# A change to a kernel

A Trainium2 kernel in Tile for eight cores. Each change is traced through the code before it is run; then its result is given, and at the end why.

## The inputs

From the reference program:

~~~python
D_MODEL = 1024
BATCH = 1
SEQ = 2048
DEPTH = 1
CHUNK = 64
POOL_WIDTH = D_MODEL // 2
POOL_GROUPS = 4
POOL_GROUP_DIM = POOL_WIDTH // POOL_GROUPS
POOL_WINDOWS = (2, 4, 8, 16)
CONV_WIDTH = D_MODEL // 2
CONV_K = 31
D_FF = 4 * D_MODEL
IN_COLS = POOL_WIDTH + 2 * CONV_WIDTH + 2 * D_MODEL
EPS = 1e-6
kernel_name = "hybrid_pool_conformer_conv_gated_block"
_drawn_inputs = setup_float32
def setup_float32(seed: int = 0) -> dict:
    key = jax.random.key(0)
    ks = jax.random.split(key, 20)
    L, D = DEPTH, D_MODEL
    nrm = lambda k, shape, fan_in: jax.random.normal(k, shape, jnp.float32) * (fan_in ** -0.5)
    gain = lambda k, shape: 1.0 + 0.05 * jax.random.normal(k, shape, jnp.float32)
    return {
        "x": jax.random.normal(ks[0], (BATCH, SEQ, D), jnp.float32),
        "norm_mix_pre": gain(ks[1], (L, D)),
        "w_in": nrm(ks[2], (L, D, IN_COLS), D),
        "pool_w": nrm(ks[3], (L, POOL_GROUPS, POOL_GROUP_DIM, POOL_GROUP_DIM), POOL_GROUP_DIM),
        "pool_scale": gain(ks[4], (L, POOL_WIDTH)),
        "w_pool_out": nrm(ks[5], (L, POOL_WIDTH, D), POOL_WIDTH),
        "conv_w": nrm(ks[6], (L, CONV_K, CONV_WIDTH), CONV_K),
        "conv_b": 0.02 * jax.random.normal(ks[7], (L, CONV_WIDTH), jnp.float32),
        "conv_ln_g": gain(ks[8], (L, CONV_WIDTH)),
        "conv_ln_b": 0.02 * jax.random.normal(ks[9], (L, CONV_WIDTH), jnp.float32),
        "w_conv_out": nrm(ks[10], (L, CONV_WIDTH, D), CONV_WIDTH),
        "w_o": nrm(ks[11], (L, D, D), D),
        "norm_mix_post": gain(ks[12], (L, D)),
        "norm_mlp_pre": gain(ks[13], (L, D)),
        "w_up": nrm(ks[14], (L, D, D_FF), D),
        "w_down": nrm(ks[15], (L, D_FF, D), D_FF),
        "norm_mlp_post": gain(ks[16], (L, D)),
    }
def setup_float32(seed=0):
    import zlib
    import numpy as np
    out = dict(_drawn_inputs(seed))
    spreads = {}
    factors = {'conv_b': 3.583, 'conv_ln_b': 6.818}
    for name, (base, spread) in spreads.items():
        noise = np.random.default_rng([zlib.crc32(name.encode()), seed]).standard_normal(out[name].shape)
        drawn = base * np.exp(spread * noise) if base else spread * noise
        out[name] = __import__('jax').numpy.asarray(drawn.astype(out[name].dtype))
    for name, factor in factors.items():
        out[name] = (out[name] * factor).astype(out[name].dtype)
    return out
def setup_inputs():
    return {k: jnp.asarray(v).astype(jnp.bfloat16) for k, v in setup_float32(0).items()}
~~~

## The kernel

This version passes the check below.

~~~python
import contextlib
import numpy as np
import concourse.bass as bass
from concourse import mybir
from concourse.libnrt import PhysicalAddress, get_dma_mask_from_physical, logical_to_physical_core_id
BF = mybir.dt.bfloat16
F32 = mybir.dt.float32
ACT = mybir.ActivationFunctionType
ALU = mybir.AluOpType
D = 1024
S = 2048
R = 256
H = 32
HU = 16
RH = R + H
RU = R + HU
EPS = 1e-6
KB = 1024
VW = 284
def input_shard_spec():
    return {"x": (None, ("core_a", "core_b", "hbm"), None)}
def _consts():
    t = np.zeros((8, 128, 64), np.float32)
    for c in range(8):
        for g, w in enumerate((2, 4, 8, 16)):
            for i in range(16):
                t[c, :, g * 16 + i] = 1.0 / min(c * R + i + 1, w)
    return t
def _sums():
    p = np.arange(128)
    return (p[:, None] % 32 == p[None, :] % 32).astype(np.float32)
def kernel(tc, ins, outs):
    nc = tc.nc
    out = outs[0]
    x = ins["x"]
    pid_a = nc.scalar.partition_id()
    cst_d = nc.inline_tensor(_consts(), name="cst_tab")
    sum_d = nc.inline_tensor(_sums(), name="sum_tab")
    with contextlib.ExitStack() as ctx:
        cp = ctx.enter_context(tc.sbuf_pool(name="cp", bufs=1))
        sp = ctx.enter_context(tc.sbuf_pool(name="sp", bufs=2))
        E0 = 136 * KB
        SL = [8 * KB * i for i in range(13)]
        G0 = 104 * KB
        offs = {}
        def at(name, shape, dt_, off):
            offs[name] = off
            return cp.tile(shape, dt_, name=name, tag=name, offset=off)
        eoff = [E0]
        def seq(name, shape, dt_):
            n = mybir.dt.size(dt_)
            for d_ in shape[1:]:
                n *= d_
            t = at(name, shape, dt_, eoff[0])
            eoff[0] += (n + 31) // 32 * 32
            return t
        ps = ctx.enter_context(tc.psum_pool(name="ps", bufs=4))
        pn = ctx.enter_context(tc.psum_pool(name="pn", bufs=4))
        def pst(name, dt_=F32):
            return ps.tile([128, 512], dt_, name=name, tag="mm")
        def nat(name):
            return pn.tile([128, 512], F32, name=name, tag="nat")
        xa = seq("xa", [128, 2, D], BF)
        cst = seq("cst", [128, 64], F32)
        idf = seq("idf", [128, 128], F32)
        idb = seq("idb", [128, 128], BF)
        g1r = seq("g1r", [8, 128], BF)
        for i in range(2):
            for h in (0, 512):
                nc.sync.dma_start(out=xa[:, i, h:h + 512], in_=x[0, 128 * i:128 * i + 128, h:h + 512])
        nc.gpsimd.dma_start(out=g1r[:], in_=ins["norm_mix_pre"][0, :].rearrange("(r p) -> r p", p=128))
        nc.scalar.preload_act_table(ACT.Sigmoid)
        nc.gpsimd.memset(idb[:], 1.0)
        nc.gpsimd.affine_select(idb[:], idb[:], [[1, 128]], ALU.is_equal, 0.0, base=0, channel_multiplier=-1)
        cwr = seq("cwr", [128, 4, 32], BF)
        nc.gpsimd.memset(cwr[:], 0.0)
        w_in = ins["w_in"][0, :, :].rearrange("(k p) n -> p k n", p=128)
        def after(inst, prev):
            tc.add_manual_dep(inst.ins, prev.ins.name, mybir.DependencyInfo(mybir.DependencyClass.NoSync, mybir.DependencyReason.DATA), reason="order")
            return inst
        chain = []
        def big(t_ap, src, depth=2):
            d = nc.sync.dma_start(out=t_ap, in_=src)
            if len(chain) >= depth:
                tc.add_manual_dep(d.ins, chain[-depth], mybir.DependencyInfo(mybir.DependencyClass.Sync, mybir.DependencyReason.DATA), reason="load depth")
            chain.append(d.ins.name)
        def wload(src, k, n, nm, off, depth=2):
            t = at(nm, [128, k, n], BF, off)
            big(t[:], src, depth)
            return t
        wglu = []
        for c, cuts in ((1, (0, 1, 2, 4, 6, 8)), (0, (0, 2, 4, 6, 8))):
            t = at(f"wglu{c}", [128, 8, 512], BF, SL[c])
            for k0, k1 in zip(cuts, cuts[1:]):
                big(t[:, k0:k1, :], w_in[:, k0:k1, 512 + c * 512:1024 + c * 512], 6)
            wglu.append(t)
        wgate, wa = wglu
        cw = ins["conv_w"]
        for j in range(4):
            q0 = 1 if j == 0 else 0
            nc.sync.dma_start(out=cwr[16 * q0:128, j, :], in_=cw[0, 4 * q0 + j - 1:31:4, :].rearrange("q (G c) -> q G c", c=32))
        wpool = at("wpool", [128, 8, 512], BF, SL[2])
        for h in range(2):
            big(wpool[:, :, 256 * h:256 * h + 256], w_in[:, :, 256 * h:256 * h + 256], 5)
        vrow = seq("vrow", [24, 128], BF)
        for nm, r0, n in (("pool_scale", 0, 4), ("conv_b", 4, 4), ("conv_ln_g", 8, 4), ("conv_ln_b", 12, 4), ("norm_mlp_pre", 16, 8)):
            nc.sync.dma_start(out=vrow[r0:r0 + n, :], in_=ins[nm][0, :].rearrange("(r p) -> r p", p=128))
        wg = [wload(w_in[:, :, 1536 + 512 * i: 1536 + 512 * (i + 1)], 8, 512, f"wg{i}", SL[3 + i]) for i in range(2)]
        wg += [wload(w_in[:, :, 1536 + 512 * i: 1536 + 512 * (i + 1)], 8, 512, f"wg{i}", SL[3 + i]) for i in range(2, 4)]
        pw = seq("pw", [128, 4, 128], BF)
        nc.sync.dma_start(out=pw[:], in_=ins["pool_w"][0, :, :, :].rearrange("g c d -> c g d"))
        wpo = wload(ins["w_pool_out"][0, :, :].rearrange("(k p) n -> p k n", p=128), 4, 1024, "wpo", SL[7])
        wco = wload(ins["w_conv_out"][0, :, :].rearrange("(k p) n -> p k n", p=128), 4, 1024, "wco", SL[8])
        w_o = ins["w_o"][0, :, :].rearrange("(k p) n -> p k n", p=128)
        wo = [wload(w_o[:, 4 * i:4 * i + 4, :], 4, 1024, f"wo{i}", SL[9 + i]) for i in range(2)]
        w_up = ins["w_up"][0, :, :].rearrange("(k p) n -> p k n", p=128)
        def load_up(i):
            return wload(w_up[:, :, 512 * i:512 * (i + 1)], 8, 512, f"wup{i}", SL[(11, 0, 1, 2, 3, 4, 12, 5)[i]])
        wup = [load_up(0)]
        gpost = seq("gpost", [128, D], BF)
        nc.sync.dma_start(out=gpost[:], in_=ins["norm_mix_post"][0:1, :].to_broadcast([128, D]))
        ones = seq("ones", [128, 128], BF)
        nc.vector.memset(ones[:], 1.0)
        mhalf = seq("mhalf", [128, 2], F32)
        nc.vector.memset(mhalf[:], -0.5)
        epst = seq("epst", [128, 1], F32)
        nc.vector.memset(epst[:], EPS)
        warm = at("warm", [128, 512], BF, SL[12])
        nc.vector.memset(warm[:], 0.0)
        nc.vector.tensor_copy(idf[:], idb[:])
        eye = seq("eye", [128, 32], F32)
        nc.vector.tensor_tensor(eye[:], idf[:, 0:32], idf[:, 32:64], ALU.add)
        for b in (2, 3):
            leye = nc.vector.tensor_tensor(eye[:], eye[:], idf[:, 32 * b:32 * b + 32], ALU.add)
        hv = seq("hv", [128, 4, H], BF)
        hu = seq("hu", [128, 4, HU], F32)
        nc.vector.memset(hv[:], 0.0)
        nc.vector.memset(hu[:], 0.0)
        ROWS = ((0, 64), (64, 64), (128, 64), (192, 32), (224, 32))
        NG = len(ROWS)
        WID = [D * n // 128 for _, n in ROWS]
        goff = [128 * r0 for r0, _ in ROWS]
        everys = [at(f"every{i}", [128, 8, WID[i]], BF, G0 + goff[i]) for i in range(NG)]
        cc = ctx.enter_context(tc.collective(replica_groups=[list(range(8))], shared_outs=[t[:] for t in (hv, hu, *everys)], sems=2 + NG))
        def arms(engines):
            for arm in tc.SwitchCoreId(engines, n=256):
                rank = arm.logical % 8
                base = arm.logical - rank
                phys = [logical_to_physical_core_id(base + r, arm.node_id_4) for r in range(8)]
                yield arm, rank, phys
        def send(arm, phys, rank, to, dst, src, sem):
            pa = PhysicalAddress.from_phys(phys[to], node_id=arm.node_id_4)
            cc.remote_dma(dst, src, remote_sem=sem, pid=pa.pnc, routing_id=pa.rid, dma_engine_mask=get_dma_mask_from_physical(phys[rank], phys[to]))
        def count(phys, frm, to):
            return get_dma_mask_from_physical(phys[frm], phys[to]).bit_count()
        pw0 = pst("pwarm")
        for i in range(4):
            nc.tensor.matmul(pw0[:], lhsT=ones[:], rhs=warm[:], start=True, stop=True)
        def pow_half(dst, src, w):
            return nc.gpsimd.tensor_tensor(dst, src, mhalf[:src.shape[0], :w], ALU.pow)
        def small(nm):
            return sp.tile([128, 1], F32, name=nm, tag=nm)
        def mean_sq(sa, sb, nm, prev=None):
            ms = small(nm)
            f_ = nc.vector.tensor_scalar(sa[:], sa[:], 1.0 / D, EPS, ALU.mult, ALU.add)
            if prev:
                after(f_, prev)
            nc.vector.tensor_scalar(ms[:], sb[:], 1.0 / D, sa[:], ALU.mult, ALU.add)
            rs = sp.tile([128, 1], F32, name=nm + "r", tag=nm + "r")
            pow_half(rs[:], ms[:], 1)
            return rs
        def diag2(rs):
            hi = sp.tile([128, 128], BF, name="dfh", tag="dfh")
            lo = sp.tile([128, 128], BF, name="dfl", tag="dfl")
            nc.vector.tensor_scalar(hi[:], idb[:], rs, None, ALU.mult)
            nc.vector.scalar_tensor_tensor(lo[:], idf[:], rs, hi[:], ALU.mult, ALU.subtract)
            return hi, lo
        def spread(p, d2):
            f_ = nc.tensor.matmul(p, lhsT=ones[:], rhs=d2[0][:], start=True, stop=False)
            nc.tensor.matmul(p, lhsT=ones[:], rhs=d2[1][:], start=False, stop=True)
            return f_
        hT = seq("hT", [128, 8, R], BF)
        offM = eoff[0]
        eoff[0] += 4608
        offV = eoff[0]
        eoff[0] += 16 * KB + 1280
        jk = [at(f"jk{i}", [128, D], BF, offV + 2 * KB * i) for i in range(4)]
        g1T = seq("g1T", [128, 8], F32)
        sx = [[small(f"sx{i}{h}") for h in range(2)] for i in range(2)]
        def sumsq(i, dv=None, ac=None):
            d = nc.vector.tensor_tensor_reduce(jk[2 * i][:, :512], xa[:, i, :512], xa[:, i, :512], 1.0, 0.0, ALU.mult, ALU.add, sx[i][0][:])
            a = nc.scalar.activation(jk[2 * i + 1][:, :512], xa[:, i, 512:], ACT.Square, accum_out=sx[i][1][:])
            after(d, dv)
            if ac:
                after(a, ac)
        def rdiag(i):
            return diag2(mean_sq(sx[i][0], sx[i][1], f"n1{i}", dv)[:])
        sumsq(0, leye)
        pTs = [pn.tile([128, 2, R], BF, name="pT", tag="nat") for _ in range(4)]
        for i in range(2):
            for k in (0, 2, 1, 3, 4, 6, 5, 7):
                xt = nc.tensor.transpose(pTs[2 * (k // 4) + k % 2][:, k // 2 % 2, 128 * i:128 * i + 128], xa[:, i, k * 128:(k + 1) * 128], idb[:])
                if i == 0 and k == 7:
                    ptg = pst("ptg", BF)
                    after(nc.tensor.transpose(ptg[:, :8], g1r[:], idb[:8, :8]), xt)
                    nc.vector.tensor_copy(g1T[:], ptg[:, :8])
        for k in range(0, 8, 2):
            dv = nc.vector.tensor_scalar(hT[:, k, :], pTs[2 * (k // 4)][:, k // 2 % 2, :], g1T[:, k:k + 1], None, ALU.mult)
            ac = nc.scalar.activation(hT[:, k + 1, :], pTs[2 * (k // 4) + 1][:, k // 2 % 2, :], ACT.Copy, scale=g1T[:, k + 1:k + 2])
        sumsq(1, dv, ac)
        dfx = [rdiag(0), rdiag(1)]
        def mm(p, w, rhs, nk):
            for k in range(nk):
                nc.tensor.matmul(p, lhsT=w(k), rhs=rhs(k), start=(k == 0), stop=(k == nk - 1))
        v = seq("v", [128, 4, RH], BF)
        vs = seq("vs", [128, 4, R], BF)
        bc1 = seq("bc1", [128, R], F32)
        def scaled(p):
            t = sp.tile([128, R], F32, name="rl", tag="f1k", bufs=5)
            nc.vector.tensor_tensor(t[:], p[:, :R], bc1[:], ALU.mult)
            return t
        pgs = [pst("pg") for _ in range(4)]
        for k in range(8):
            for ct in range(4):
                lg = nc.tensor.matmul(pgs[ct][:, :R], lhsT=wgate[:, k, ct * 128:ct * 128 + 128], rhs=hT[:, k, :], start=(k == 0), stop=(k == 7))
        pas = {}
        def glu_a(c0, ks):
            if ks[0] == 0:
                pas[c0], pas[c0 + 1] = nat("pa"), nat("pa")
            for k in ks:
                for c_ in (c0, c0 + 1):
                    m_ = nc.tensor.matmul(pas[c_][:, :R], lhsT=wa[:, k, c_ * 128:c_ * 128 + 128], rhs=hT[:, k, :], start=(k == 0), stop=(k == 7))
            return m_
        lg = glu_a(0, range(0, 2))
        pbx = nat("pbx")
        for i in range(2):
            after(spread(pbx[:, i * 128:i * 128 + 128], dfx[i]), lg)
        nc.scalar.copy(bc1[:], pbx[:, :R])
        hTn = at("hTn", [128, 8, R], BF, SL[1])
        for k in range(8):
            nc.gpsimd.tensor_tensor(hTn[:, k, :], hT[:, k, :], bc1[:], ALU.mult)
        sgs = []
        for ct in range(4):
            sg = sp.tile([128, R], BF, name="sg", tag="bh", bufs=4)
            lsg = nc.scalar.activation(sg[:], scaled(pgs[ct])[:], ACT.Sigmoid)
            sgs.append(sg)
        glu_a(0, range(2, 8))
        for ct in range(4):
            if ct == 2:
                glu_a(2, range(8))
            pa = pas[ct]
            nc.vector.tensor_tensor(v[:, ct, H:], scaled(pa)[:], sgs[ct][:], ALU.mult)
            if ct == 2:
                pt = pst("pt", BF)
                nc.tensor.transpose(pt[:, 128:256], cwr[:].rearrange("p j c -> p (j c)"), idb[:])
                wq = seq("wq", [128, 128], BF)
                nc.vector.tensor_copy(wq[:], pt[:, 128:256])
                wst = at("wst", [128, 128, 32], BF, SL[12])
                for h in range(4):
                    hs = slice(32 * h, 32 * h + 32)
                    nc.gpsimd.tensor_tensor(wst[:, hs, :], eye[:, None, :].to_broadcast([128, 32, 32]),
                                            wq[:, hs, None].to_broadcast([128, 32, 32]), ALU.mult)
        V = at("V", [128, 4, 4, VW], BF, offV)
        offs["ups"] = offV
        sga = at("sga", [128, 8, R], BF, offV + 9088)
        sgb = at("sgb", [128, 8, R], BF, offV + 9088 + 4 * KB)
        after(nc.scalar.dma_start(out=cst[:], in_=cst_d[bass.ds(pid_a, 1), :, :].rearrange("o p f -> (o p) f")), lsg)
        vsd = seq("vsd", [128, 4, H], BF)
        nc.vector.tensor_copy(vsd[:], v[:, :, R:])
        for arm, rank, phys in arms([mybir.EngineType.Pool]):
            if rank < 7:
                send(arm, phys, rank, rank + 1, hv[:], vsd[:], cc.sems[0])
            else:
                cc.wait_entry_barrier(synchronizes=[hv[:]])
            if rank > 0:
                cc.wait_inc(cc.sems[0], count(phys, rank - 1, rank), acquire=[hv[:]])
        us = []
        usd = seq("usd", [128, 4, HU], F32)
        for g in range(4):
            pu = pst("pu")
            mm(pu[:, :R], lambda k: wpool[:, k, g * 128:(g + 1) * 128], lambda k: hT[:, k, :], 8)
            u = at(f"u{g}", [128, RU], F32, offM + 1152 * g)
            lu = nc.vector.tensor_tensor(u[:, HU:], pu[:, :R], bc1[:], ALU.mult)
            nc.scalar.copy(usd[:, g, :], u[:, RU - HU:])
            us.append(u)
        vT = seq("vT", [128, 24], F32)
        pt2 = pst("pt", BF)
        nc.tensor.transpose(pt2[:, :24], vrow[:], idb[:24, :24])
        nc.vector.tensor_copy(vT[:], pt2[:, :24])
        for arm, rank, phys in arms([mybir.EngineType.Pool]):
            if rank < 7:
                send(arm, phys, rank, rank + 1, hu[:], usd[:], cc.sems[1])
            if rank > 0:
                cc.wait_inc(cc.sems[1], count(phys, rank - 1, rank), acquire=[hu[:]])
        def replicas(g, js):
            for j in js:
                replicas.last = nc.vector.tensor_copy(V[32 * j:32 * j + 32, g, :, :], v[32 * g:32 * g + 32, :, 1 + j:1 + j + VW])
        pooled = seq("pooled", [128, 4, R], BF)
        mixed = seq("mixed", [128, 4, R], BF)
        vcb = seq("vcb", [128, 4, R], BF)
        vsq = seq("vsq", [128, 4, R], BF)
        def gates(dst, half, ts, prev=None):
            for t in ts:
                pgt = pst("pgt")
                w = wg[half * 2 + t // 4]
                for k in range(8):
                    nc.tensor.matmul(pgt[:, :R], lhsT=w[:, k, (t % 4) * 128:(t % 4) * 128 + 128], rhs=hTn[:, k, :], start=(k == 0), stop=(k == 7))
                sg_ = nc.scalar.activation(dst[:, t, :], pgt[:, :R], ACT.Sigmoid)
                if prev:
                    after(sg_, prev)
        gates(sga, 0, range(4))
        after(nc.vector.tensor_copy(v[:, :, 0:H], hv[:]), lu)
        for i in range(8):
            if i < 7:
                gates(*((sga, 0, [4 + i]) if i < 4 else (sgb, 1, [i - 4])))
            replicas(i // 2, (0, 1) if i % 2 == 0 else (2, 3))
        accv, accq = [], []
        for ct in range(4):
            pc = pst("pc")
            for q in range(8):
                for g in range(4):
                    nc.tensor.matmul(pc[32 * g:32 * g + 32, :R], lhsT=wst[:, q * 16 + ct * 4 + g, :], rhs=V[:, g, ct, 4 * q:4 * q + R],
                                     start=(q == 0), stop=(q == 7), tile_position=(0, 32 * g))
            nc.scalar.activation(vsq[:, ct, :], pc[:, :R], ACT.Square, bias=vT[:, 4 + ct:5 + ct])
            nc.vector.tensor_scalar(vcb[:, ct, :], pc[:, :R], vT[:, 4 + ct:5 + ct], None, ALU.add)
            if ct in (1, 2):
                for src, acc, eng in ((vcb, accv, nc.vector), (vsq, accq, nc.gpsimd)):
                    acc.append(sp.tile([128, R], F32, name="acc", tag="f1k", bufs=5) if ct == 1 else sp.tile([128, R], BF, name="acb", tag="acb", bufs=2))
                    eng.tensor_tensor(acc[-1][:], src[:, 0, :] if ct == 1 else acc[0][:], src[:, ct, :], ALU.add)
        for g in (3, 2, 1, 0):
            eng = nc.gpsimd if g < 3 else nc.vector
            u = us[g]
            ch = eng.tensor_copy(u[:, 0:HU], hu[:, g, :])
            if g == 3:
                after(ch, replicas.last)
            cur, lo = u, 0
            for j in range(g + 1):
                sh = 1 << j
                nxt = sp.tile([128, RH], F32, name=f"ws{j}", tag="wsd" if g == 3 else "wsp")
                lo += sh
                eng.tensor_tensor(nxt[:, lo:RU], cur[:, lo:RU], cur[:, lo - sh:RU - sh], ALU.add)
                cur = nxt
            wn = 2 << g
            tmp = sp.tile([128, 16], F32, name="ptmp")
            eng.tensor_tensor(tmp[:], cur[:, HU:HU + 16], cst[:, g * 16:16 + g * 16], ALU.mult)
            eng.tensor_tensor(pooled[:, g, 0:16], tmp[:], u[:, HU:HU + 16], ALU.subtract)
            lp = nc.vector.scalar_tensor_tensor(pooled[:, g, 16:], cur[:, HU + 16:RU], 1.0 / wn, u[:, HU + 16:], ALU.mult, ALU.subtract)
        gates(sgb, 1, [3])
        st = pst("st")
        for c0, ts in ((0, (vcb[:, 3, :], accv[1][:])), (R, (vsq[:, 3, :], accq[1][:]))):
            for i in range(2):
                nc.tensor.matmul(st[:, c0:c0 + R], lhsT=ones[:], rhs=ts[i], start=(i == 0), stop=(i == 1))
        mu = seq("mu", [128, R], F32)
        lmu = nc.scalar.activation(mu[:], st[:, 0:R], ACT.Copy, scale=1.0 / 512)
        var = seq("var", [128, R], F32)
        nc.vector.tensor_tensor(var[:], mu[:], mu[:], ALU.mult)
        nc.vector.scalar_tensor_tensor(var[:], st[:, R:], 1.0 / 512, var[:], ALU.mult, ALU.subtract)
        lvar = nc.vector.tensor_scalar(var[:], var[:], 0.0, None, ALU.max)
        lts = after(nc.scalar.preload_act_table(ACT.Abs_reciprocal_sqrt), lmu)
        lrs = var
        lars = nc.scalar.activation(lrs[:], var[:], ACT.Abs_reciprocal_sqrt, bias=epst[:])
        lts = after(nc.scalar.preload_act_table(ACT.Sigmoid), lars)
        for g in range(4):
            pm = nat("pm")
            nc.tensor.matmul(pm[:, :R], lhsT=pw[:, g, :], rhs=pooled[:, g, :], start=True, stop=True)
            lmx = after(nc.vector.tensor_scalar(mixed[:, g, :], pm[:, :R], vT[:, g:g + 1], None, ALU.mult), lvar)
        cen = []
        for ct in range(4):
            t1 = sp.tile([128, R], F32, name="cen", tag="f1k", bufs=5)
            c_ = nc.gpsimd.tensor_tensor(t1[:], vcb[:, ct, :], mu[:], ALU.subtract)
            cen.append(t1)
        gates(sgb, 1, range(4, 8), lts)
        yls = at("yl", [128, 4, R], BF, offV)
        for ct in range(4):
            lyl = after(nc.vector.tensor_tensor(yls[:, ct, :], cen[ct][:], lrs[:], ALU.mult), lmx)
        for ct in range(4):
            yl = yls[:, ct, :]
            t4 = sp.tile([128, R], BF, name="ln4", tag="bh", bufs=4)
            lid = nc.scalar.activation(t4[:], yl, ACT.Sigmoid, scale=vT[:, 8 + ct:9 + ct], bias=vT[:, 12 + ct:13 + ct])
            ya = sp.tile([128, R], BF, name="ya", tag="acb", bufs=2)
            lya = nc.gpsimd.tensor_scalar(ya[:], yl, vT[:, 8 + ct:9 + ct], vT[:, 12 + ct:13 + ct], ALU.mult, ALU.add)
            after(nc.vector.tensor_tensor(vs[:, ct, :], ya[:], t4[:], ALU.mult), lyl)
        wup += [load_up(i) for i in range(1, 8)]
        after(nc.scalar.preload_act_table(ACT.Abs_reciprocal_sqrt), lid)
        def rrms(dst, src, bias, scale=1.0 / D):
            nc.scalar.activation(dst, src, ACT.Abs_reciprocal_sqrt, scale=scale, bias=bias)
        mg = at("mg", [128, 8, R], BF, offM)
        for t in range(8):
            pA = pst("pA")
            mm(pA[:, :R], lambda k: wpo[:, k, t * 128:(t + 1) * 128], lambda k: mixed[:, k, :], 4)
            nc.vector.tensor_tensor(mg[:, t, :], pA[:, :R], sga[:, t, :], ALU.mult)
        for t in range(8):
            pB = pst("pB")
            mm(pB[:, :R], lambda k: wco[:, k, t * 128:(t + 1) * 128], lambda k: vs[:, k, :], 4)
            t5 = sp.tile([128, R], BF, name="mb", tag="bh", bufs=4)
            nc.vector.tensor_tensor(t5[:], pB[:, :R], sgb[:, t, :], ALU.mult)
            nc.vector.tensor_tensor(mg[:, t, :], t5[:], mg[:, t, :], ALU.add)
        w_dn = ins["w_down"][0, :, :].rearrange("(k p) n -> p k n", p=128)
        def load_dn(i):
            return wload(w_dn[:, 4 * i:4 * i + 4, :], 4, 1024, f"wdn{i}", SL[(6, 7, 8, 9, 10, 11, 0, 1)[i]])
        wdn = [load_dn(i) for i in range(3)]
        x1 = at("x1", [128, 2, D], F32, offs["pooled"])
        x1b = at("x1b", [128, 2, D], BF, offs["v"])
        h2T = at("h2T", [128, 8, R], BF, offs["hT"])
        r24 = seq("r24", [128, 2, 2], F32)
        ups = at("ups", [128, 32, R], BF, offV)
        rs_o = [None, None]
        po_sq = {}
        def oproj(rt, h, ks=range(8)):
            hs = slice(h * 512, h * 512 + 512)
            if ks[0] == 0:
                po_sq[rt, h] = (nat("po"), small("ss" + "ab"[h]))
            po, sq = po_sq[rt, h]
            for k in ks:
                nc.tensor.matmul(po[:], lhsT=mg[:, k, rt * 128:(rt + 1) * 128], rhs=wo[k // 4][:, k % 4, hs], start=(k == 0), stop=(k == 7))
            if ks[-1] == 7:
                jk = sp.tile([128, D], BF, name="junk", tag="junk", bufs=1)
                nc.scalar.activation(jk[:, :512], po[:], ACT.Square, accum_out=sq[:])
                nc.vector.tensor_tensor(x1[:, rt, hs], po[:], gpost[:, hs], ALU.mult)
        def onorm(rt):
            sa, sb = po_sq[rt, 0][1], po_sq[rt, 1][1]
            rs_o[rt] = small(f"rso{rt}")
            nc.vector.tensor_scalar(sa[:], sa[:], 1.0 / D, EPS, ALU.mult, ALU.add)
            rrms(rs_o[rt][:], sb[:], sa[:])
            for h in range(2):
                hs = slice(h * 512, h * 512 + 512)
                nc.vector.scalar_tensor_tensor(x1b[:, rt, hs], x1[:, rt, hs], rs_o[rt][:], xa[:, rt, hs], ALU.mult, ALU.add)
        def trans(rt):
            for h in range(2):
                p = ps.tile([128, 4, 128], BF, name="p2T", tag="mm")
                for k in range(4):
                    nc.tensor.transpose(p[:, k, :], x1b[:, rt, (h * 4 + k) * 128:(h * 4 + k + 1) * 128], idb[:])
                if h == 0:
                    nc.vector.tensor_tensor(h2T[:, 0:4, rt * 128:(rt + 1) * 128], p[:], vT[:, 16:20, None].to_broadcast([128, 4, 128]), ALU.mult)
                else:
                    for k in range(4, 8):
                        nc.scalar.activation(h2T[:, k, rt * 128:(rt + 1) * 128], p[:, k - 4, :], ACT.Copy, scale=vT[:, 16 + k:17 + k])
        def norm2(rt):
            jk = sp.tile([128, D], BF, name="junk", tag="junk", bufs=1)
            s2 = small("s2")
            nc.scalar.activation(jk[:], x1b[:, rt, :], ACT.Square, accum_out=s2[:])
            nc.vector.tensor_scalar(s2[:], s2[:], 1.0 / D, EPS, ALU.mult, ALU.add)
            nc.vector.reciprocal(r24[:, rt, 0:1], s2[:])
            nc.vector.scalar_tensor_tensor(r24[:, rt, 1:2], r24[:, rt, 0:1], 1.0 / D, r24[:, rt, 0:1], ALU.mult, ALU.mult)
        def up_mm(p, f, rs_):
            w = wup[f // 4]
            mm(p, lambda k: w[:, k, (f % 4) * 128:(f % 4) * 128 + 128], lambda k: h2T[:, k, rs_], 8)
        def up_quad(rt, f0):
            p = nat("pq")
            for i in range(4):
                up_mm(p[:, i * 128:(i + 1) * 128], f0 + i, slice(rt * 128, rt * 128 + 128))
            return p
        def up_quad_evac(rt, f0, p):
            t = at(f"rl{rt}_{f0}", [128, 4, 128], F32, offs["mg"] + 2 * KB * (f0 // 4 % 2))
            nc.vector.tensor_scalar(t[:], p[:].rearrange("p (f r) -> p f r", f=4), 0.0, None, ALU.max)
            nc.scalar.activation(ups[:, f0:f0 + 4, rt * 128:(rt + 1) * 128], t[:], ACT.Square)
        oproj(0, 0)
        oproj(0, 1)
        onorm(0)
        oproj(1, 0)
        oproj(1, 1, range(0, 5))
        trans(0)
        oproj(1, 1, range(5, 8))
        onorm(1)
        norm2(0)
        q0 = [up_quad(0, 0), up_quad(0, 4)]
        trans(1)
        up_quad_evac(0, 0, q0[0])
        up_quad_evac(0, 4, q0[1])
        q0.append(up_quad(0, 8))
        norm2(1)
        q1 = [up_quad(1, 0)]
        up_quad_evac(0, 8, q0[2])
        for f0 in (4, 8):
            q1.append(up_quad(1, f0))
        for i in range(3):
            up_quad_evac(1, 4 * i, q1[i])
        wdn += [load_dn(i) for i in (3, 4, 5)]
        for f in range(12, 32):
            pf = pst("pf")
            up_mm(pf[:, :R], f, slice(0, R))
            rl = sp.tile([128, R], F32, name="rl", tag="f1k", bufs=5)
            lup = nc.vector.tensor_scalar(rl[:], pf[:, :R], 0.0, None, ALU.max)
            nc.scalar.activation(ups[:, f, :], rl[:], ACT.Square)
            if f in (15, 19):
                wdn.append(load_dn(6 + (f - 15) // 4))
            if f in (18, 22):
                rt = (f - 18) // 4
                after(nc.vector.scalar_tensor_tensor(x1[:, rt, :], x1[:, rt, :], rs_o[rt][:], xa[:, rt, :], ALU.mult, ALU.add), lup)
        assert eoff[0] <= 208 * KB - 15 * KB, eoff[0] / KB
        sums = seq("sums", [128, 128], F32)
        after(nc.gpsimd.dma_start(out=sums[:], in_=sum_d[:, :]), lya)
        gmlp = seq("gmlp", [128, D], BF)
        after(nc.gpsimd.dma_start(out=gmlp[:], in_=ins["norm_mlp_post"][0:1, :].to_broadcast([128, D])), lya)
        gms = {}
        for n in (64, 32):
            w_ = D * n // 128
            gms[n] = at(f"gm{n}", [128, w_], BF, offs["xa"] + (0 if n == 64 else KB))
            for q in range(128 // n):
                after(nc.vector.tensor_copy(gms[n][n * q:n * q + n, :], gmlp[n * q:n * q + n, w_ * q:w_ * q + w_]), lup)
        res, fgs, xg, rg = [], [], [], []
        for i, (r0, n) in enumerate(ROWS):
            w_ = WID[i]
            res.append(everys[i][:, 0, :])
            fgs.append(at(f"fg{i}", [128, w_], F32, SL[2] + goff[i] // 4))
            xg.append(at(f"xg{i}", [128, w_], F32, SL[3] + goff[i] // 4))
            rg.append(seq(f"rg{i}", [128, 2], F32))
            for q in range(128 // n):
                nc.vector.tensor_copy(rg[i][n * q:n * q + n, :], r24[r0 % 128:r0 % 128 + n, r0 // 128, :])
                nc.vector.tensor_copy(xg[i][n * q:n * q + n, :], x1[r0 % 128:r0 % 128 + n, r0 // 128, w_ * q:w_ * q + w_])
        nc.vector.tensor_scalar(sums[:], sums[:], rg[NG - 1][:, 1:2], None, ALU.mult)
        sqs = {}
        def dn(i, ks):
            r0, n = ROWS[i]
            w_ = WID[i]
            if ks[0] == 0:
                sqs[i] = (nat("pd"), small("ssq"))
            pd = sqs[i][0]
            for k in ks:
                for q in range(128 // n):
                    nc.tensor.matmul(pd[n * q:n * q + n, :w_], lhsT=ups[:, k, r0:r0 + n], rhs=wdn[k // 4][:, k % 4, w_ * q:w_ * q + w_],
                                     start=(k == 0), stop=(k == 31), tile_position=(0, n * q))
        def dn_sq(i):
            pd, sq = sqs[i]
            w_ = WID[i]
            jk = sp.tile([128, D], BF, name="junk", tag="junk", bufs=1)
            nc.scalar.activation(jk[:, :w_], pd[:, :w_], ACT.Square, accum_out=sq[:])
        def dn_sum(i):
            rs = small("rsd")
            sq = sqs[i][1]
            n = ROWS[i][1]
            if i == NG - 1:
                pt_ = pst("psum")
                nc.tensor.matmul(pt_[:, 0:1], lhsT=sums[:].bitcast(mybir.dt.float32r), rhs=sq[:].bitcast(mybir.dt.float32r), start=True, stop=True)
                rrms(rs[:], pt_[:, 0:1], epst[:], 1.0)
                return rs
            if n == 32:
                t = small("sqp")
                for p0, p1 in ((0, 64), (64, 0)):
                    nc.vector.tensor_tensor(t[p0:p0 + 64, :], sq[p0:p0 + 64, :], sq[p1:p1 + 64, :], ALU.add)
                sq = t
            o = small("sqo")
            for p0 in range(0, 128, n):
                p1 = p0 ^ n
                nc.vector.tensor_tensor(o[p0:p0 + n, :], sq[p0:p0 + n, :], sq[p1:p1 + n, :], ALU.add)
            rrms(rs[:], o[:], epst[:], rg[i][:, 1:2])
            return rs
        def dn_fg(i):
            pd = sqs[i][0]
            w_ = WID[i]
            nc.vector.scalar_tensor_tensor(fgs[i][:], pd[:, :w_], rg[i][:, 0:1], gms[ROWS[i][1]][:], ALU.mult, ALU.mult)
        def store(i, eng, qs):
            r0, n = ROWS[i]
            Q = 128 // n
            o = out[0, :, :].rearrange("(r x) (q c) -> q x r c", r=8, q=Q)[:, r0:r0 + n, :, :]
            if qs is None:
                eng.dma_start(out=o[:, :, 0, :], in_=everys[i][:, 0, :])
                return
            for q in qs:
                eng.dma_start(out=o[q][:, 1:, :], in_=everys[i][n * q:n * q + n, 1:, :])
        def gather(i):
            e_ = everys[i]
            Q = 128 // ROWS[i][1]
            last = [] if i == NG - 1 else []
            for arm, rank, phys in arms([mybir.EngineType.Pool, mybir.EngineType.SP] + last):
                if rank:
                    if i == NG - 1:
                        for j in range(i):
                            nc.gpsimd.memset(everys[j][0:1, 0, 0:1], 0.0)
                    send(arm, phys, rank, 0, e_[:, rank, :], res[i], cc.sems[2 + i])
                else:
                    store(i, nc.sync, None)
                    cc.wait_inc(cc.sems[2 + i], sum(count(phys, r, 0) for r in range(1, 8)), acquire=[e_[:, 1:, :]])
                    if i == NG - 1:
                        store(i, nc.sync, (0, 1, 2))
                        store(i, nc.gpsimd, (3,))
                    else:
                        store(i, nc.sync, range(Q))
        dn(0, range(32))
        dn_sq(0)
        dn_fg(0)
        for i in range(NG):
            if i + 1 < NG:
                dn(i + 1, range(8))
            rs = dn_sum(i)
            if i == NG - 1:
                dn_fg(i)
            nc.vector.scalar_tensor_tensor(res[i], fgs[i][:], rs[:], xg[i][:], ALU.mult, ALU.add)
            gather(i)
            if i + 1 < NG:
                dn(i + 1, range(8, 32))
                dn_sq(i + 1)
                if i + 2 < NG:
                    dn_fg(i + 1)
~~~

## The check

Each version is built for the chip and then run in the instruction-level simulator with its race detector on. The run must end, and the outputs must be finite and agree with the reference within bounds. A version can fail by a data race, a semaphore race, a deadlock, NaN or inf, wrong values, a read of memory that it has not written, or a refusal by the build. The simulator fills memory that was never written with NaN and refuses most reads of bytes that still belong to an earlier tile. Tile gives a tile its slot at its first write; tiles of one tag take their slots in the order in which the code first writes them, while other ready work may be reordered; a deadlock over slots is found when the kernel is built.

## Change 1, to the kernel above

~~~diff
--- before.py
+++ after.py
@@ -141,7 +141,7 @@
         WID = [D * n // 128 for _, n in ROWS]
         goff = [128 * r0 for r0, _ in ROWS]
         everys = [at(f"every{i}", [128, 8, WID[i]], BF, G0 + goff[i]) for i in range(NG)]
-        cc = ctx.enter_context(tc.collective(replica_groups=[list(range(8))], shared_outs=[t[:] for t in (hv, hu, *everys)], sems=2 + NG))
+        cc = ctx.enter_context(tc.collective(replica_groups=[list(range(8))], shared_outs=[t[:] for t in (hv, hu, *everys)], sems=1 + NG))
         def arms(engines):
             for arm in tc.SwitchCoreId(engines, n=256):
                 rank = arm.logical % 8
@@ -561,21 +561,25 @@
         def gather(i):
             e_ = everys[i]
             Q = 128 // ROWS[i][1]
-            last = [] if i == NG - 1 else []
-            for arm, rank, phys in arms([mybir.EngineType.Pool, mybir.EngineType.SP] + last):
+            parts = [(slice(0, 128), cc.sems[i])] if i < NG - 1 else [(slice(64 * j, 64 * j + 64), cc.sems[i + j]) for j in range(2)]
+            for arm, rank, phys in arms([mybir.EngineType.Pool, mybir.EngineType.SP] ):
                 if rank:
                     if i == NG - 1:
                         for j in range(i):
                             nc.gpsimd.memset(everys[j][0:1, 0, 0:1], 0.0)
-                    send(arm, phys, rank, 0, e_[:, rank, :], res[i], cc.sems[2 + i])
+                    for ps_, sem in parts:
+                        send(arm, phys, rank, 0, e_[ps_, rank, :], res[i][ps_, :], sem)
                 else:
                     store(i, nc.sync, None)
-                    cc.wait_inc(cc.sems[2 + i], sum(count(phys, r, 0) for r in range(1, 8)), acquire=[e_[:, 1:, :]])
-                    if i == NG - 1:
-                        store(i, nc.sync, (0, 1, 2))
-                        store(i, nc.gpsimd, (3,))
-                    else:
-                        store(i, nc.sync, range(Q))
+                    for j, (ps_, sem) in enumerate(parts):
+                        cc.wait_inc(sem, sum(count(phys, r, 0) for r in range(1, 8)), acquire=[e_[ps_, 1:, :]])
+                        if i < NG - 1:
+                            store(i, nc.sync, range(Q))
+                        elif j == 0:
+                            store(i, nc.sync, (0,))
+                            store(i, nc.gpsimd, (1,))
+                        else:
+                            store(i, nc.sync, (2, 3))
         dn(0, range(32))
         dn_sq(0)
         dn_fg(0)
~~~

### Trace

1. Hunks in order.
   - Hunk 1, the `tc.collective(...)` line: `sems=2 + NG` becomes `sems=1 + NG`. With `NG = len(ROWS)` = 5 that is 7 down to 6, indices 0..5.
   - Hunk 2a, `gather`: the empty `last` list goes. `parts` is new: one (0..127, `cc.sems[i]`) pair for i = 0..3, and two 64-partition pairs with `cc.sems[4]` and `cc.sems[5]` for i = 4.
   - Hunk 2b, rank > 0: one `send` per part, on `e_[ps_, rank, :]` and `res[i][ps_, :]`.
   - Hunk 2c, rank 0: one `wait_inc` per part with `acquire=[e_[ps_, 1:, :]]`, then stores. For i = 4 the stores are q = 0 on SP, q = 1 on Pool, then q = 2, 3 on SP.
   - No pool tag, tile shape or PSUM bank is touched.

2. Index range. For i = 0, 1, 2, 3 `parts` uses sems 0, 1, 2, 3. For i = 4 the test `i < NG - 1` is 4 < 4, false, so j = 0, 1 gives sems 4 and 5. The highest index is 5 and six exist. The halo code still uses `cc.sems[0]` and `cc.sems[1]`. No index is out of range, but sems 0 and 1 now have two uses each.

3. Can gather 0 and the `hv` halo meet in one semaphore on one core? The halo line is `send(arm, phys, rank, rank + 1, hv[:], vsd[:], cc.sems[0])` under `if rank < 7`. Its targets are cores 1..7: rank 0 writes core 1, rank 3 writes core 4, rank 6 writes core 7, and rank 7 sends nothing. Nothing wraps round to core 0. The halo wait is under `if rank > 0`, so core 0 never waits there.
   The gather line is `send(arm, phys, rank, 0, ...)` under `if rank:`, so its increments land only on core 0. Its wait is in the `else` arm, only core 0. A `remote_sem` is counted on the core that `phys[to]` addresses. Core 0's sem 0 therefore gets gather 0's increments alone, and each core 1..7's sem 0 gets one halo sender's increments alone.

4. The same question for sem 1. `send(arm, phys, rank, rank + 1, hu[:], usd[:], cc.sems[1])` again has targets 1..7 and a wait for rank > 0. Gather 1 targets core 0 only. The two sets of receiving cores are disjoint. An early rank 5 sending gather 0 while core 0 is still in its halo phase also does no harm: core 0 has no halo wait for that increment to satisfy. The only remaining question is whether `wait_inc` keeps a count that goes wrong when one handle is waited on in different arms. Its implementation is not printed. In the passing code the 256 arms each call it on one handle with their own count, and no single core waits twice on a handle, before or after the change: core 0 waits once on each of sems 0..5, cores 1..7 once on sems 0 and 1.

5. Counts. Core 0 waits for `sum(count(phys, r, 0) for r in range(1, 8))` per part. For i = 0..3 there is one send from each of ranks 1..7, which is what the sum counts. For i = 4 each rank makes two sends, the first on sem 4 and the second on sem 5, so each semaphore gets one send per rank with the same mask. Does a send of 64 partitions give fewer increments than one of 128? The expected number comes from the mask's bits, `get_dma_mask_from_physical(...).bit_count()`, and not from the shape. The mask is the same for both halves, and 64 divides by any power of two up to 16 just as 128 does. How the remote descriptors spread for a general mask is not printed. The sum agrees on the printed lines.

6. Two DMAs in flight on one semaphore? The Trainium skill on DMA warns that with two in-flight transfers on a shared semaphore a wait can pass before the first has landed. Here both halves from rank 3, say, may be in flight together, but on sems 4 and 5. The seven senders sharing sem 4 are all awaited as a full sum, so no subset can satisfy the wait. Completion order between the halves does not matter, since each has its own wait.

7. What does core 0 read after each wait? `ROWS[4]` is (224, 32), so n = 32 and Q = 4. Store q takes partitions 32q..32q+31.
   - j = 0 acquires partitions 0..63, slots 1..7. Stores q = 0 (0..31) and q = 1 (32..63) follow.
   - j = 1 acquires 64..127. Stores q = 2 (64..95) and q = 3 (96..127) follow.
   Each store reads only acquired partitions and slots `1:`. The union is the whole block with no gap or overlap. For i = 0..2, n = 64 and Q = 2; for i = 3, Q = 4; all use one part and `range(Q)`, the earlier code path.

8. Is the second half still arriving while the first half is read? Yes, it can be: remote writes to partitions 64..127 may land during stores of 0..63. Those are different bytes. Local slot 0 is `res[4]`, stored by `store(i, nc.sync, None)`, and remote writes use slots 1..7. The DRAM columns also differ per q through `(q c) -> q`. The Pool store of q = 1 has its dependency through the acquire's tile access, which Tile tracks across engines. No unordered pair appears.

9. Sender side. `res[i]` is `everys[i][:, 0, :]`, a [128, 256] view for i = 4; `res[i][ps_, :]` is [64, 256], and `e_[ps_, rank, :]` is [64, 256] too. Shapes match, both are BF, so there is no cast. Both are SBUF with a DMA, whose partition comes from dim 0 here, starting at 0 or 64. `res[4]` is written in full by `scalar_tensor_tensor(res[i], ...)` before `gather(i)`, so both halves are filled. The source columns are slot 0, and no core's incoming writes target slot 0.

10. The memsets `everys[j][0:1, 0, 0:1]` for j = 0..3 still precede the last sends on ranks 1..7. Each overwrites a word that send j read; Tile's write-after-read tracking orders it behind that send. They stay outside the `parts` loop, so they run once. Core 0 has no memset, and its slot-0 data is stored intact.

11. Deadlock? Core 0's new sequence is wait sem 4, two stores, wait sem 5, two stores. The senders issue both sends without waiting on core 0 in between, so neither wait depends on a later action of core 0. If the Pool queue carries the wait, the q = 1 store's issue between the waits depends only on the first acquire. The queue cannot close a cycle.

12. Names. `ps_` is a loop variable and does not replace the pool `ps`; `pst("psum")` in `dn_sum` is unaffected. `sem` and `parts` are local. Removing `last` leaves no later use, since `arms([... Pool, SP] )` is complete without it.

13. Weighing. The riskiest new access is the reuse of sems 0 and 1 by the gathers. It closes on `if rank < 7: send(... rank + 1 ...)` against `send(arm, phys, rank, 0, ...)`: halo increments reach only cores 1..7 and gather increments only core 0. The split of the last gather has matched counts, matched halves and legal operands. The residual doubt is the unseen accounting of `wait_inc` when one handle serves two purposes, and the increments of a 64-partition remote send. The forecast is that the version passes.

Verdict before the run: it passes the check (chance of passing: 83 in 100).

### Result

The version failed with a semaphore race.

~~~text
concourse.bass_interp.WorkerRaceCondition: Worker process crashed during simulation: 1 (exit code 1)
Worker 1 raised bass_rust.SemaphoreRace: core 6 (I-2667) increments semaphore 101:collective_0_88 from 16 to 24 and is ordered neither after DVE's earlier waits for it nor after every update those waits counted: on hardware it may be what one of them saw instead.
~~~

## Trying a fix

The message names core 6's increment of collective_0 from 16 to 24, unordered with DVE's earlier waits. A wait announced in Switch arms also binds dependents after the join, which wait for the largest announced count; the join pads the other arms. Rank 0 announces no halo count, yet its `nc.vector.tensor_copy(v[:, :, 0:H], hv[:])` waits on `cc.sems[0]`. `parts` now puts gather 0's sends to core 0 on that slot. Core 6's send follows neither that wait nor the padding, so it could satisfy the wait. `cc.sems[1]` has the same slip through `hu` and gather 1. Gathers need slots apart from the halos', and each last half needs its own, since nothing orders senders after core 0's earlier waits: 2 + NG + 1 slots.

~~~diff
--- before.py
+++ after.py
@@ -142,5 +142,5 @@
         goff = [128 * r0 for r0, _ in ROWS]
         everys = [at(f"every{i}", [128, 8, WID[i]], BF, G0 + goff[i]) for i in range(NG)]
-        cc = ctx.enter_context(tc.collective(replica_groups=[list(range(8))], shared_outs=[t[:] for t in (hv, hu, *everys)], sems=1 + NG))
+        cc = ctx.enter_context(tc.collective(replica_groups=[list(range(8))], shared_outs=[t[:] for t in (hv, hu, *everys)], sems=3 + NG))
         def arms(engines):
             for arm in tc.SwitchCoreId(engines, n=256):
@@ -562,5 +562,5 @@
             e_ = everys[i]
             Q = 128 // ROWS[i][1]
-            parts = [(slice(0, 128), cc.sems[i])] if i < NG - 1 else [(slice(64 * j, 64 * j + 64), cc.sems[i + j]) for j in range(2)]
+            parts = [(slice(0, 128), cc.sems[2 + i])] if i < NG - 1 else [(slice(64 * j, 64 * j + 64), cc.sems[2 + i + j]) for j in range(2)]
             for arm, rank, phys in arms([mybir.EngineType.Pool, mybir.EngineType.SP] ):
                 if rank:
~~~

Halos keep slots 0 and 1, gathers 0 to 3 take 2 to 5, and the last halves take 6 and 7, so each slot carries one announced use and no gather increment can meet a halo wait. The highest index, 7, fits eight slots. The new risk is eight semaphores where the passing kernel had seven. The count of a 64-partition send, or its ordering, may also hide a second fault. A pass is more likely than not. Chance of passing: 85 in 100.

The patched version was refused by the build.

~~~text
[INTERNAL_ERROR] [NCC_INLA001] Unhandled exception with message: === BIR verification failed ===
Reason: Instruction output is consumed by FP32r matmult I-4552 but is not rounded to FP32r
Instruction: I-4549
Opcode: Activation
Instruction Source: (Activation: I-4549)Source Kernel "test_kernel:timed_kernel"File "kernel.py",line 527
~~~

### A second try, on top of the first

The semaphore race is not in this message: the build now refuses the version, for a different reason. Activation I-4549, at line 527 of kernel.py, feeds FP32r matmult I-4552 without rounding its output to FP32r. The only such matmul printed is in `dn_sum`, where `sums[:]` and `sq[:]` are merely bitcast to `float32r`. `sq` is a plain F32 tile written through `accum_out=sq[:]` by the Square activation of `dn_sq`, so that activation is likely I-4549. `sums` comes from an F32 `tensor_scalar` and is no more rounded than `sq`. Neither change 1 nor the first patch edits these lines. The repair has to match the matmul to its producers; reading both tiles as the F32 they are covers both operands and leaves the producers and other readers of `sq` alone.

~~~diff
--- before.py
+++ after.py
@@ -532,5 +532,5 @@
             if i == NG - 1:
                 pt_ = pst("psum")
-                nc.tensor.matmul(pt_[:, 0:1], lhsT=sums[:].bitcast(mybir.dt.float32r), rhs=sq[:].bitcast(mybir.dt.float32r), start=True, stop=True)
+                nc.tensor.matmul(pt_[:, 0:1], lhsT=sums[:], rhs=sq[:], start=True, stop=True)
                 rrms(rs[:], pt_[:, 0:1], epst[:], 1.0)
                 return rs
~~~

With no `float32r` operand left in the printed kernel, the rounding rule has nothing to refuse. Both operands are F32, the output is one F32 column in PSUM, and the sum over 128 partitions keeps its meaning, with values at least as exact. Slots, tiles and waits stay the same. The remaining risk is a further build rule, or a fault in the split gather that the refusal may hide; both weigh less than the repair. Chance of passing: 87 in 100.

The patched version passed the check.

The run shows the semaphore race and the build refusal both gone; it was not run on a chip. The slot hunk cures the race and gives up the cut to six semaphores; the split stays. The `dn_sum` hunk gives up FP32r. Its need is not settled, since the first kernel passed with the same bitcasts; counting back from line 532 in the header of the last hunk puts line 527 on the Square activation of `dn_sq`, so I-4549 is that activation.

## Why change 1 failed

The deciding rule is a settled fact of the tools: counts announced in switch arms are levelled at the join, so a reader after it waits on every core, also where the arm announced nothing. Before the change `cc.sems[2 + i]` kept every gather off the halo slots, so the wait and padding on core 0 met no remote increment.

The refusal has its own rule, which the build states for Activation I-4549: its output, which FP32r matmult I-4552 consumes, must be rounded to FP32r. In the refused version the bitcast at the reader did not satisfy it. Why this applied to the version after the first patch and not to the first kernel, which has the same lines, is not printed.

On a chip only the checker objects: no core sends `hv` or `hu` to core 0, so an early wait there reads the same zeros, and the gather's total still needs every increment (not run).

The trace in hindsight. Steps 3 and 4 looked at the right reuse and closed it wrongly: "Core 0's sem 0 therefore gets gather 0's increments alone", and "core 0 waits once on each of sems 0..5". Step 3's "core 0 never waits there" and step 4's "core 0 has no halo wait for that increment to satisfy" are false for the same reason, and so is "no single core waits twice on a handle" after the change. Step 4's "the 256 arms each call it" is also false: the rank 0 arms make no halo call, and only they make the gather call. For the same reason step 3's claim that sem 0 on cores 1..7 gets "one halo sender's increments alone" and step 4's "cores 1..7 once on sems 0 and 1" are false: the join after gathers 0 and 1 pads those cores too, and every announced count is waited for at the end of the kernel. The steps assumed that an arm without `wait_inc` leaves its core without a wait or an increment, although the readers of `hv` and `hu` after the loops run on all eight cores.

Step 11 treats `wait_inc` as an instruction that holds core 0's sequence. It only declares a count, and the stores wait through `acquire=`. Step 13 repeats the disjoint-cores argument. The index count in step 2 and the partition ranges in step 7 hold. No step looked at the FP32r matmul in `dn_sum`, which the change does not touch; the patched version reads its operands as F32.

To carry over. When a change reuses a collective semaphore whose counts differ by switch arm, count on every core the padding that the join adds and the wait of each dependent after the join, then check that each remote increment which such a wait does not count is ordered after the wait, or after the increments that the wait counted.
